# A change to a kernel

A Trainium2 kernel in raw Bass. Each change is traced through the code before it is run; then its result is given, and at the end why.

## The inputs

From the reference program:

~~~python
D_MODEL = 1024
BATCH = 1
SEQ = 256
DEPTH = 2
N_MIXERS = 2
SB_HEADS = 16
SB_HEAD_DIM = D_MODEL // SB_HEADS
Q_BLOCK = 128
D_RNN = (D_MODEL * 5) // 4
LRU_BLOCKS = 10
LRU_BLOCK_W = D_RNN // LRU_BLOCKS
CONV_W = 4
LRU_C = 8.0
D_FF = ((8 * D_MODEL // 3 + 127) // 128) * 128
N_SUB = 3
MACARON_W = 0.5
EPS = 1e-6
N_SB_LAYERS = (DEPTH + 1) // 2
N_LRU_LAYERS = DEPTH // 2
DEPTH_2 = 4
CHUNK = 64
N_MIXERS_2 = 3
MLA_HEADS = 16
QK_NOPE = 64
QK_ROPE = 32
V_HEAD = 64
Q_LORA = 384
KV_LORA = 256
ROPE_THETA = 10000.0
CONV_WIDTH = 31
POOL_WINDOWS = (2, 4, 8, 16)
POOL_GROUPS = len(POOL_WINDOWS)
D_FF_2 = 4 * D_MODEL
NORM_EPS = 1e-6
NEG_INF = -1e30
_first_inputs = second_inputs
_narrow_inputs = second_inputs
_drawn_inputs = setup_inputs
def setup_inputs(seed=0):
    out = dict(first_inputs(seed))
    for name, value in second_inputs(seed + 1).items():
        if name != "x":
            out[name + "_2"] = value
    return out
def setup_inputs(seed=0):
    import zlib
    import numpy as np
    out = dict(_drawn_inputs(seed))
    spreads = {}
    factors = {'lru_b_r': 4.537}
    for name, (base, spread) in spreads.items():
        noise = np.random.default_rng([zlib.crc32(name.encode()), seed]).standard_normal(out[name].shape)
        drawn = base * np.exp(spread * noise) if base else spread * noise
        out[name] = __import__('jax').numpy.asarray(drawn.astype(out[name].dtype))
    for name, factor in factors.items():
        out[name] = (out[name] * factor).astype(out[name].dtype)
    return out
~~~

## The kernel

This version passes the check below. Parts that the changes do not touch are left out, as marked.

~~~python
from contextlib import ExitStack
import numpy as np
import concourse.bass as bass
from concourse import mybir
F32 = mybir.dt.float32
F32R = mybir.dt.float32r
I32 = mybir.dt.int32
ALU = mybir.AluOpType
ACT = mybir.ActivationFunctionType
AX_X = mybir.AxisListType.X
P = 128
D = 1024
S = 256
KD = D // P
# ... lines 15 to 18 left out
HEADS, DH = 16, 64
NOPE, ROPE, VH = 64, 32, 64
QL, KVL = 384, 256
# ... lines 22 to 27 stand in the diff
MODC = 3 * D
CH = 2048
PC = CH // 2
RAWS = 4
# ... lines 32 to 34 left out
FIRSTS = 7
# ... lines 36 to 38 left out
    for name, count in shapes:
# ... lines 40 to 42 left out
class Counts:
    def __init__(self):
        self.n = {}
    def get(self, what):
        return self.n.get(what, 0)
    def add(self, what, by):
        self.n[what] = self.get(what) + by
    def next(self, what):
        self.add(what, 1)
        return self.get(what) - 1
# ... lines 53 to 56 left out
def tiles(pair, width=2):
# ... lines 58 to 61 left out
def build(nc, t, out, stop=None):
    ctx = ExitStack()
    def sb(name, shape, dt=F32):
        return ctx.enter_context(nc.sbuf_tensor(name, shape, dt))
    def sem(name):
        return ctx.enter_context(nc.semaphore(name))
    with ctx:
# ... lines 69 to 74 left out
        tmp = sb("tmp", [P, KD, S])
        a_hi = sb("a_hi", [P, KD, S], F32R)
        a_lo = sb("a_lo", [P, KD, S], F32R)
        sig = sb("sig", [P, 2, 2, S])
        ev = sb("ev", [P, 2, 2, S])
        ones = sb("ones", [P, P])
# ... lines 81 to 83 left out
        eps_col = sb("eps_col", [P, 1])
        lsp = sb("lsp", [P, 6, NB])
        rms = sb("rms", [P, 2, S])
        inv = sb("inv", [P, 2, S])
        rope = sb("rope", [P, S])
# ... lines 89 to 91 left out
        low = sb("low", [P, HEADS, 2])
        total = sb("total", [P, HEADS, 2])
        part = sb("part", [P, HEADS, 2])
# ... lines 95 to 105 left out
        ROW, NROW = param_rows(vec)
        vectors = {name: as_rows(t[name]) for name, _ in vec}
        for name, count in vec:
# ... lines 109 to 113 left out
        def col(name, i, n=1):
            return cols[:, ROW[name] + i:ROW[name] + i + n]
# ... lines 116 to 134 left out
        def two(buf, m):
            return buf[:, 2 * (m % 3):2 * (m % 3) + 2, :]
# ... lines 137 to 152 left out
        v = place([("ph", [P, KD, PP], F32), ("pa", [P, KD, PP], F32), ("pb", [P, KD, PP], F32), ("pp", [P, KD, S], F32)])
# ... lines 154 to 162 stand in the diff
        bk = ctx.enter_context(nc.psum_tensor("bk", [P, 8, 512], F32))
        landed = [sem(f"landed{i}") for i in range(RAWS)]
        hi_ready = sem("hi_ready")
        lo_ready = sem("lo_ready")
        piece_used = sem("piece_used")
        bank_free = [sem("bank_free0"), sem("bank_free1")]
# ... lines 169 to 174 left out
        sq_ready = sem("sq_ready")
        mean_done = sem("mean_done")
        rms_ready = sem("rms_ready")
# ... lines 178 to 198 left out
        ohi_ready = sem("ohi_ready")
# ... lines 200 to 221 left out
        rope_in = sem("rope_in")
# ... lines 223 to 240 stand in the diff
        pool_done = sem("pool_done")
# ... lines 242 to 253 left out
        dve_step = sem("dve_step")
        pool_step = sem("pool_step")
# ... lines 256 to 258 left out
        CHUNKS = {"ffn1": 34, "sb": 16, "lru": 16, "mla": 14, "ffn2": 32, "conv": 12, "pool": 1}
        WJOBS = {"ffn1": 13, "sb": 8, "lru": 7, "mla": 12, "ffn2": 10, "conv": 7, "pool": 2}
        PAIRS = {"ffn1": 11, "ffn2": 16}
        GROUPS = {"ffn1": 2, "sb": 1, "mla": 1, "ffn2": 1}
        stages, c, w, hid, grp = [], 0, 0, 0, 1
# ... lines 264 to 283 left out
        for st in stages:
# ... lines 285 to 288 left out
        def split(p):
            h = p % 2
            whole = [(lambda o: o, lambda r: r[:, h * PC:h * PC + PC])]
            st = [z for z in stages if 2 * z["c"] <= p][-1]
# ... lines 293 to 305 stand in the diff
                n, wide, at, cw = (2 - h) * 4, NOPE + ROPE, h * 8 * (NOPE + ROPE), P
                e = NOPE
# ... lines 308 to 313 left out
        def sq_pair(q):
            return (sig, ev)[q // 2][:, q % 2, :, :]
# ... lines 316 to 328 left out
        def is_free(eng, w, i=0):
            eng.wait_ge(bank_free[w % 2], w // 2 + 1 + i)
        def is_read(eng, w, i=0):
            eng.wait_ge(bank_free[w % 2], w // 2 + 2 + i)
        def is_done(eng, c, i=0):
            eng.wait_ge(piece_used, OPS + 2 * c + 8 * i)
        def job_banks(w, n=4, width=S):
            return bk[:, 4 * (w % 2):4 * (w % 2) + n, 0:width]
# ... lines 337 to 340 left out
        def _(sp):
# ... lines 342 to 347 left out
            def some(c, w, kt, n, col0, wide):
                chunk(c, w[kt * P:(kt + n) * P, col0:col0 + wide].rearrange("(k p) m -> p k m", p=P),
                      lambda r: r[:, 0:n * wide].rearrange("p (k m) -> p k m", m=wide))
# ... lines 351 to 368 left out
            for st in stages:
# ... lines 370 to 404 left out
                            plain(c + 16 + 8 * m + k, w2, 4 * k, 4, 512 * m)
# ... lines 406 to 418 stand in the diff
                    for b in range(8):
                        narrow(c + b, t["conv_w_pw1_2"][0], b // 2 * 256 + (1 - b % 2) * D)
                    for b in range(4):
                        plain(c + 8 + b, t["conv_w_pw2_2"][0], 4 * (b % 2), 4, 512 * (b // 2))
                elif st["kind"] == "pool":
                    sp.wait_ge(lo_ready, 2 * c + 2)
                    for kt in range(2):
                        sp.dma_start(raw[:, c % RAWS, kt * PC:(kt + 1) * PC].rearrange("p (g m) -> p g m", m=256),
                                     t["pool_w_2"][0].rearrange("g (k p) m -> k p g m", p=P)[kt])\
                            .then_inc(landed[c % RAWS] if kt else pool_landed, 16)
# ... lines 429 to 432 left out
        def _(pool):
# ... lines 434 to 448 left out
            def mod_next(g, r):
                if r < KD:
                    mod_load(g, r)
                elif g < LAST_GROUP:
                    mod_load(g + 1, 0)
# ... lines 454 to 492 left out
            pool.memset(rrow[:, 1, :], 1.0).then_inc(pool_step, 1)
            pool.wait_ge(pool_step, 2)
# ... lines 495 to 499 left out
            pool.affine_select(out=tri[:, :], in_=one1[:, :], compare_op=ALU.is_ge, fill=0.0, base=0,
# ... lines 501 to 518 stand in the diff
                if st["kind"] == "ffn2":
                    g, n = st["groups"], st["hid"]
# ... lines 521 to 528 left out
                    if g:
# ... lines 530 to 544 stand in the diff
                        if n - CONV_DVE >= DIAGS:
# ... lines 546 to 588 left out
        def _(act):
# ... lines 590 to 592 left out
            def pieces(a, b, i=0):
                for p in range(a, b):
                    c = p // 2
                    if p >= NPIECE or p - 1 in double:
                        continue
                    act.wait_ge(piece_used, p + 1 + 8 * i)
                    act.wait_ge(landed[c % RAWS], 16 * (c // RAWS + 1) + 16 * i)
                    if st_pool and p == 2 * st_pool[0]["c"]:
                        act.wait_ge(pool_landed, 16)
                    for o, r in split(p):
                        ins = act.activation(o(w_hi[:, p % OPS, :]), r(raw[:, c % RAWS, :]), ACT.Copy)
                    ins.then_inc(hi_ready, 2 if p in double else 1)
            def squares(src, dst, n):
                for q in range(0, n, 2):
                    b = min(q + 2, n)
                    act.activation(dst[:, q:b, :], src[:, q:b, :], ACT.Square).then_inc(sq_ready, b - q)
# ... lines 609 to 619 left out
            def root(w, scale=1.0):
                act.wait_ge(mean_done, k.next("mean") + 1)
                act.activation(rms[:, k.next("root") % 2, :], job_flat(w, S), ACT.Sqrt, bias=eps_col[:, 0:1], scale=scale).then_inc(rms_ready, 1)
# ... lines 623 to 639 left out
            def y_gated(g, w, f, scale=None, bias=None):
                act.activation(tmp[:, f, :], job_banks(w + f // 4)[:, f % 4, :], ACT.Identity, bias=0.0 if bias is None else bias(f),
                               scale=mv_g[:, g, f:f + 1] if scale is None else scale(f)).then_inc(yg_ready, 1)
# ... lines 643 to 651 left out
            def y_tail(g, w, c, b1=None, b2=None):
# ... lines 653 to 659 left out
                for f, sq in ((4, 1), (4, 0), (5, 1), (5, 0), (6, 1), (7, 1), (6, 0), (7, 0)):
                    if sq:
                        tile(f)
                        y_square(w, f, bias=b1)
                    else:
                        y_gated(g, w, f, bias=b2)
# ... lines 666 to 675 stand in the diff
            act.activation(cact[:, KD:2 * KD], col("c_2", 0, KD), ACT.Silu)
            act.activation(lsp[:, 0, :], col("lru_lambda", 0, NB), ACT.Abs).then_inc(cact_ready, 1)
            act.wait_ge(cact_ready, 1)
            act.activation(lsp[:, 1, :], lsp[:, 0, :], ACT.Exp, scale=-1.0).then_inc(cact_ready, 1)
            pieces(0, 2)
            for st in stages:
                p, c, w, g = 2 * st["c"], st["c"], st["w"], st["n"]
                if after(g) == "first":
# ... lines 684 to 687 left out
                    act.activation(rope[NOPE:P, :], rs[NOPE:P, 0, :], ACT.Sin).then_inc(rope_ready, 1)
# ... lines 689 to 702 left out
                if st["kind"] == "ffn2":
# ... lines 704 to 706 left out
                    with act.Fori(0, 4) as i:
                        for b in range(2):
# ... lines 709 to 711 left out
                            for e in range(2):
                                if e:
                                    is_read(act, w + b, i)
                                else:
                                    act.wait_ge(prod_ready, 8 * st["nth"] + 2 * i + b + 1)
# ... lines 717 to 719 left out
                    y_first(g, w + 8, c + 24)
# ... lines 721 to 766 stand in the diff
                            h = m - 2
# ... lines 768 to 776 stand in the diff
                    y_tail(g, w + 10, c + 14)
                elif st["kind"] == "conv":
                    with act.Fori(0, 2) as i:
                        for b in range(2):
                            pieces(p + 4 + 4 * b, p + 8 + 4 * b, i)
                            is_done(act, c + 1 + 2 * b, i)
                            for e in range(2):
                                ins = act.activation(sig[:, b, e, :], job_banks(w + b)[:, e, :], ACT.Sigmoid,
                                                     bias=cols[:, bass.ds(4 * i + ROW["conv_b_pw1_2"] + KD + 2 * b + e, 1)])
                            ins.then_inc(csig_ready, 1)
                    for n in range(CONV_DVE, KD):
                        act.wait_ge(dw_done, n - CONV_DVE + 1)
                        act.activation(cacc[:, n, :], job_banks(w + 4)[:, n - CONV_DVE, :], ACT.Identity,
                                       bias=col("conv_b_dw_2", n)).then_inc(conv_act, 1)
# ... lines 791 to 903 left out
        def _(pe):
# ... lines 905 to 918 left out
                def go(wh, wl, xh, xl, first, last):
                    for m in range(4):
                        o = job_banks(w)[:, m, :]
                        s = slice(P * m, P * m + P)
                        pe.matmul(o, wh[:, s], xh, start=first, stop=False)
                        pe.matmul(o, wh[:, s], xl, start=False, stop=False)
                        ins = pe.matmul(o, wl[:, s], xh, start=False, stop=last)
                    return ins
                return go
            def by_token(w):
                def go(wh, wl, xh, xl, first, last):
                    for b in range(2):
                        o = job_banks(w, 2, 512)[:, b, :]
                        s = slice(P * b, P * b + P)
                        pe.matmul(o, xh[:, s], wh, start=first, stop=False)
                        pe.matmul(o, xh[:, s], wl, start=False, stop=False)
                        ins = pe.matmul(o, xl[:, s], wh, start=False, stop=last)
                    return ins
# ... lines 937 to 989 left out
            def gate_up(c, w, i, second=None, act_from=None):
                is_free(pe, w, i)
                for q in range(4):
# ... lines 993 to 1004 left out
                    ins.then_inc(piece_used, 1)
                    if second is not None and q == 1:
                        second()
            def mean(w, src, n, ready=None):
                is_free(pe, w)
                for j in range(n):
                    if ready is not None:
                        ready(j)
                    else:
                        pe.wait_ge(sq_ready, k.next("sq") + 1)
                    ins = pe.matmul(job_flat(w, S), ones[:, :], src(j), start=(j == 0), stop=(j == n - 1))
                ins.then_inc(mean_done, 1)
# ... lines 1017 to 1028 stand in the diff
                    ins.then_inc(o_done, 1)
                if h == HEADS - 1:
                    k.add("oact", HEADS // 2)
# ... lines 1032 to 1063 left out
            for st in stages:
# ... lines 1065 to 1082 left out
                elif st["kind"] == "mla":
                    C = (lambda f: cn_hi[:, f, :], lambda f: cn_lo[:, f, :])
                    nc_ = 3 * st["nth"]
                    def by_columns(w, starts):
                        def go(p, r, f, xs, first, last):
                            wh, wl = (z[:, p % OPS, :] for z in (w_hi, w_lo))
                            xh, xl = (z(f) for z in xs)
                            for m, a in enumerate(starts(r)):
                                o = job_banks(w)[:, m, :]
                                pe.matmul(o, wh[:, a:a + P], xh, start=first, stop=False)
                                pe.matmul(o, wh[:, a:a + P], xl, start=False, stop=False)
# ... lines 1094 to 1100 stand in the diff
                            p = 2 * (c + 2 * n) + q
                            pe.wait_ge(lo_ready, 2 * RAWS + p + 1)
                            for r in range(2):
                                if n == 0:
# ... lines 1105 to 1130 stand in the diff
                            wh, wl = (z[:, (p + r) % OPS, :] for z in (w_hi, w_lo))
                            xh, xl = (z(3 + r) for z in C)
                            for m in range(4):
                                o, s = job_banks(j)[:, m, :], slice(P * m, P * m + P)
                                pe.matmul(o, wh[:, s], xh, start=(r == 0), stop=False)
                                pe.matmul(o, wh[:, s], xl, start=False, stop=False)
# ... lines 1137 to 1142 stand in the diff
                                xh, xl = (z(3 + r)[:, P * a:P * a + P] for z in C)
                                o = job_banks(j + 1, 2, 512)[:, a, :]
                                pe.matmul(o, xh, wh, start=(r == 0), stop=False)
# ... lines 1146 to 1167 stand in the diff
                            pe.wait_ge(pn_ready, m0 + h + 1)
                            if h >= 1:
# ... lines 1170 to 1182 stand in the diff
                elif st["kind"] == "conv":
# ... lines 1184 to 1297 left out
        def _(dve):
# ... lines 1299 to 1302 left out
            def own(ins):
                ins.then_inc(dve_step, 1)
                return k.next("step") + 1
            def own_wait(n):
                dve.wait_ge(dve_step, n)
            def pieces(a, b, i=0):
                for p in range(a, b):
                    c = p // 2
                    if p >= NPIECE or p - 1 in double:
                        continue
                    dve.wait_ge(hi_ready, p + 1 + 8 * i)
                    for o, r in split(p):
                        ins = dve.tensor_tensor(o(w_lo[:, p % OPS, :]), r(raw[:, c % RAWS, :]),
                                                o(w_hi[:, p % OPS, :].bitcast(F32)), ALU.subtract)
                    ins.then_inc(lo_ready, 2 if p in double else 1)
# ... lines 1318 to 1351 left out
            def inverse():
                s = k.get("rms") % 2
                dve.wait_ge(rms_ready, k.next("rms") + 1)
                own_wait(own(dve.reciprocal(inv[:, s, :], rms[:, s, :])))
                return inv[:, s, :]
# ... lines 1357 to 1384 left out
            def post(p):
                if p is not None:
                    pieces(p + 2, p + 3)
                iv = inverse()
                n = KD * k.next("posts")
                step = []
                for q in range(5):
                    if q < 4:
                        dve.wait_ge(yg_ready, n + 2 * q + 2)
                        step.append(own(dve.tensor_tensor(tmp[:, 2 * q:2 * q + 2, :], tmp[:, 2 * q:2 * q + 2, :],
                                                          iv.unsqueeze(1).to_broadcast([P, 2, S]), ALU.mult)))
                    if q:
# ... lines 1397 to 1407 stand in the diff
                    dve.wait_ge(h_ready, k.next("h") + 1)
                    dve.tensor_copy(a_hi[:, 2 * q:2 * q + 2, :], tmp[:, 2 * q:2 * q + 2, :]).then_inc(ln_hi, 1)
            def residual(w, c, m, g):
                for j in range(4):
# ... lines 1412 to 1416 left out
                    dve.scalar_tensor_tensor(out=x[:, f, :], in0=job_banks(w)[:, j, :],
                                             scalar=mv_g[:, g, f:f + 1], in1=x[:, f, :],
                                             op0=ALU.mult, op1=ALU.add).then_inc(x_ready, 1)
# ... lines 1420 to 1462 left out
            for st in stages:
# ... lines 1464 to 1473 left out
                if st["kind"] == "ffn2":
                    n = st["hid"]
                    def two_jobs(i):
                        for b in range(2):
# ... lines 1478 to 1480 left out
                            for e in range(2):
                                dve.wait_ge(sig_ready, n + 2 * b + e + 1 + 4 * i)
                                dve.wait_ge(hid_ready, n + 2 * b + e + 1 + 4 * i)
                                dve.tensor_tensor(ev[:, e, :, :], sig[:, e, :, :], sig[:, e, :, :], ALU.mult)\
                                    .then_inc(bank_free[(w + b) % 2] if e else prod_ready, 1)
# ... lines 1486 to 1488 left out
                    for u in range(8):
                        pieces(p + 36 + 4 * u, p + 39 + 4 * u - u // 7)
                        if st["groups"]:
                            mod_add(st["groups"][0], 4 + u // 2, u % 2)
                        if u < 7:
# ... lines 1494 to 1563 stand in the diff
                    dve.wait_ge(cu_zero, 1)
# ... lines 1565 to 1576 left out
                    step = {}
# ... lines 1578 to 1753 left out
~~~

## The check

Each version is built for the chip and then run in the instruction-level simulator with its race detector on. The run must end, and the outputs must be finite and agree with the reference within bounds. A version can fail by a data race, a semaphore race, a deadlock, NaN or inf, wrong values, a read of memory that it has not written, or a refusal by the build. The simulator fills memory that was never written with NaN and refuses most reads of bytes that still belong to an earlier tile. The race detector takes semaphore waits and drains, with what follows from them, as order. Queue order serves between TensorE's matmuls and transposes, except in the row-tile case below; on another engine it does not order a compute instruction's write after an earlier compute instruction's read, whatever the distance. It also counts as data races, when nothing orders them, two engines on one PSUM bank and 32-partition quadrant, reads included; two matmuls from different row tiles of one tiling mode into one bank and quadrant; and two Pool instructions in which different Q7 cores both read or both write the same 16 partitions, the cores being counted from each operand's start partition. A wait on an engine's compute instruction covers its earlier compute instructions. Most reads of SBUF or PSUM bytes last written under another tensor's name are refused, padding included.

## Change 1, to the kernel above

~~~diff
--- before.py
+++ after.py
@@ -22,6 +22,7 @@
 TAPS, WIDTH = 4, 31
 EPS = 1e-6
 NEG = -1e30
+HIDE = -2.0 ** 100
 WINDOWS = (2, 4, 8, 16)
 PADP = WINDOWS[-1]
 THETA = 10000.0
@@ -154,9 +155,9 @@
         ph, pa, pb, pp = (v[n] for n in ("ph", "pa", "pb", "pp"))
         v = place([("qf", [P, HEADS, S], F32), ("kf", [P, HEADS, S], F32), ("mvt", [P, 2, D], F32),
                    ("cn", [P, 5, S], F32), ("cn_hi", [P, 5, S], F32R), ("cn_lo", [P, 5, S], F32R),
-                   ("seen", [P, 384], F32)])
-        qf, kf, mvt, cn, cn_hi, cn_lo, seen = (
-            v[n] for n in ("qf", "kf", "mvt", "cn", "cn_hi", "cn_lo", "seen"))
+                   ("unseen", [1, 512], F32), ("unseen_r", [1, 512], F32R)])
+        qf, kf, mvt, cn, cn_hi, cn_lo, unseen, unseen_r = (
+            v[n] for n in ("qf", "kf", "mvt", "cn", "cn_hi", "cn_lo", "unseen", "unseen_r"))
         mp = place([("under_mp", [P, 2 * HEADS * S + 2 * D], F32), ("mp", [P, 6, 384], F32)])["mp"]
         mpt = tmp[:, 0:6, :].rearrange("p k s -> p (k s)").rearrange("p (n q) -> p n q", q=384)
         oout = place([("oout", [P, 2, D], F32)])["oout"]
@@ -223,18 +224,17 @@
         rope_arg = sem("rope_arg")
         rope_ready = sem("rope_ready")
         kv_done = sem("kv_done")
-        ckv_out = sem("ckv_out")
+        cq_out = sem("cq_out")
+        c_normed = sem("c_normed")
+        late_made = sem("late_made")
         nope_out = sem("nope_out")
         cnh_ready = sem("cnh_ready")
         cn_ready = sem("cn_ready")
         qf_ready = sem("qf_ready")
         kr_ready = sem("kr_ready")
-        seen_ready = sem("seen_ready")
         s_done = sem("s_done")
-        sm_ready = sem("sm_ready")
         low_ready = sem("low_ready")
         p_ready = sem("p_ready")
-        part_ready = sem("part_ready")
         pn_ready = sem("pn_ready")
         pt_done = sem("pt_done")
         pt_ready = sem("pt_ready")
@@ -293,13 +293,13 @@
             c = p // 2 - st["c"]
             if st["kind"] != "mla" or c >= 10:
                 return whole
-            if c >= 8:
+            if 4 <= c < 6:
                 return [(lambda o, e=e: o[:, 512 * e:512 * e + 512].rearrange("p (h x) -> p h x", x=NOPE),
                          lambda r, e=e: r[:, h * PC:h * PC + PC].rearrange("p (h x) -> p h x", x=NOPE + VH)
                          [:, :, NOPE * e:NOPE * e + NOPE]) for e in range(2)]
+            if 2 <= c < 4:
+                return [(lambda o: o[:, 0:2 * QL], lambda r: r[:, h * 2 * QL:(h + 1) * 2 * QL])]
             if c < 2:
-                return [(lambda o: o[:, 0:2 * QL], lambda r: r[:, h * 2 * QL:(h + 1) * 2 * QL])]
-            if c < 4:
                 n, wide, at, cw = 2, KVL + ROPE, h * 2 * (KVL + ROPE), KVL + 2 * ROPE
                 e = KVL
             else:
@@ -406,13 +406,13 @@
                 elif st["kind"] == "mla":
                     n = st["nth"]
                     for b in range(2):
-                        some(c + b, t["mla_w_dq_2"][n], 4 * b, 4, 0, QL)
+                        some(c + b, t["mla_w_dkv_2"][n], 4 * b, 4, 0, KVL + ROPE)
                     for b in range(2):
-                        some(c + 2 + b, t["mla_w_dkv_2"][n], 4 * b, 4, 0, KVL + ROPE)
+                        some(c + 2 + b, t["mla_w_dq_2"][n], 4 * b, 4, 0, QL)
+                    for b in range(2):
+                        some(c + 4 + b, t["mla_w_ukv_2"][n], 0, KVL // P, b * 1024, 1024)
                     for b in range(4):
-                        some(c + 4 + b, t["mla_w_uq_2"][n], 0, QL // P, b * 384, 384)
-                    for b in range(2):
-                        some(c + 8 + b, t["mla_w_ukv_2"][n], 0, KVL // P, b * 1024, 1024)
+                        some(c + 6 + b, t["mla_w_uq_2"][n], 0, QL // P, b * 384, 384)
                     for b in range(4):
                         plain(c + 10 + b, t["mla_w_o_2"][n], 4 * (b % 2), 4, 512 * (b // 2))
                 elif st["kind"] == "conv":
@@ -501,18 +501,6 @@
                                pattern=[[-1, P]], channel_multiplier=1).then_inc(consts, 1)
             if LAST_GROUP:
                 mod_load(1, 0)
-            def heads_low():
-                for m in range(HEADS // 2):
-                    if st["groups"] and m:
-                        mod_next(st["groups"][0], m)
-                    pool.wait_ge(part_ready, k.next("part") + 1)
-                    for e in range(2):
-                        for a in range(2):
-                            b = two(mp, m)[:, e, P * a:P + 2 * P * a]
-                            ins = pool.tensor_scalar(b, b, part[:, 2 * m + e, a:a + 1], None, ALU.mult)
-                    ins.then_inc(pn_ready, 1)
-                if st["groups"]:
-                    mod_next(st["groups"][0], KD)
             for st in stages:
                 if st["kind"] in ("mla", "conv", "pool", "lru"):
                     is_done(pool, st["c"])
@@ -530,15 +518,14 @@
                         for r in range(5, KD + 1):
                             mod_next(g[0], r)
                 elif st["kind"] == "mla":
-                    pool.memset(seen[:, :], 0.0).then_inc(pool_step, 1)
+                    pool.memset(unseen[:, :], 0.0).then_inc(pool_step, 1)
                     pool.wait_ge(pool_step, 3 + k.next("pstep"))
-                    pool.memset(seen[0:64, 64:P], NEG)
-                    pool.memset(seen[0:64, 320:384], NEG).then_inc(seen_ready, 1)
-                    for a, b in ((0, 2), (2, 3), (3, 5)):
-                        pool.wait_ge(cnh_ready, k.next("cn") + 1)
-                        pool.tensor_tensor(cn_lo[:, a:b, :], cn[:, a:b, :], cn_hi[:, a:b, :].bitcast(F32), ALU.subtract)\
-                            .then_inc(cn_ready, 1)
-                    heads_low()
+                    pool.memset(unseen[:, 0:64], 1.0)
+                    pool.memset(unseen[:, P + 64:2 * P], HIDE)
+                    pool.memset(unseen[:, P + 320:P + 384], HIDE).then_inc(late_made, 1)
+                    if st["groups"]:
+                        for r in range(1, KD + 1):
+                            mod_next(st["groups"][0], r)
                 elif st["kind"] == "conv":
                     pool.memset(cu[:, :, 0:WIDTH - 1], 0.0).then_inc(cu_zero, 1)
                     for n in range(CONV_DVE, KD):
@@ -666,10 +653,10 @@
                 root(w + 2)
                 act.wait_ge(yg_ready, KD * (nt + 1))
                 act.sem_inc(bank_free[(w + 1) % 2], 1)
-            def heads_out(n):
+            def heads_out(n, bank=4):
                 if n >= 0 and n % 2 == 0 and n // 2 < HEADS // 2:
                     act.wait_ge(o_done, k.next("o") + 1)
-                    act.activation(a_hi[:, n // 2, :], bk[:, 4 + n // 2 % 2, 0:S], ACT.Copy).then_inc(ohi_ready, 1)
+                    act.activation(a_hi[:, n // 2, :], bk[:, bank + n // 2 % 2, 0:S], ACT.Copy).then_inc(ohi_ready, 1)
             act.wait_ge(consts, 1)
             act.wait_ge(turn_read, 2)
             act.activation(cact[:, 0:KD], col("c", 0, KD), ACT.Silu)
@@ -721,46 +708,66 @@
                     pieces(p + 51, p + 67)
                     y_tail(g, w + 8, c + 32)
                 elif st["kind"] == "mla":
-                    pieces(p + 4, p + 8)
+                    nth = st["nth"]
+                    def c_high(a, b):
+                        act.wait_ge(c_normed, k.next("cn") + 1)
+                        act.activation(cn_hi[:, a:b, :], cn[:, a:b, :], ACT.Copy).then_inc(cnh_ready, 1)
+                    def c_root(bank, scale):
+                        act.wait_ge(mean_done, k.next("mean") + 1)
+                        act.activation(rms[:, k.next("root") % 2, :], bank, ACT.Sqrt, bias=eps_col[:, 0:1], scale=scale)\
+                            .then_inc(rms_ready, 1)
+                    pieces(p + 4, p + 6)
                     is_done(act, c + 2)
-                    act.activation(cn[:, 0:3, :], job_banks(w, 3), ACT.Copy).then_inc(bank_free[w % 2], 1)
-                    is_read(act, w)
-                    squares(cn[:, 0:2, :], sq_pair(0), 2)
-                    squares(cn[:, 2:3, :], sq_pair(1)[:, 0:1, :], 1)
-                    pieces(p + 8, p + 12)
+                    act.activation(sq_pair(0), job_banks(w, 2), ACT.Square).then_inc(sq_ready, 2)
+                    pieces(p + 6, p + 8)
+                    c_root(job_banks(w)[:, 3, :], D / KVL)
+                    pieces(p + 8, p + 10)
+                    c_high(3, 5)
+                    act.wait_ge(late_made, nth + 1)
+                    act.activation(unseen_r[:, :], unseen[:, :], ACT.Copy)
                     is_done(act, c + 4)
-                    act.activation(cn[:, 3:5, :], job_banks(w + 1, 2), ACT.Copy).then_inc(ckv_out, 1)
-                    act.wait_ge(ckv_out, st["nth"] + 1)
-                    squares(cn[:, 3:5, :], sq_pair(2), 2)
-                    root(w + 2, D / QL)
-                    root(w + 3, D / KVL)
-                    for b in range(4):
-                        pieces(p + 12 + 2 * b, p + 14 + 2 * b)
-                        is_done(act, c + 5 + b)
-                        act.activation(qf[0:NOPE, 4 * b:4 * b + 4, :], job_banks(w + 2 + b)[0:NOPE], ACT.Copy)\
-                            .then_inc(nope_out, 1)
+                    act.activation(sq_pair(1), job_banks(w + 1, 2), ACT.Square).then_inc(sq_ready, 2)
+                    act.activation(sq_pair(2)[:, 0, :], job_banks(w + 1)[:, 2, :], ACT.Square).then_inc(sq_ready, 1)
+                    act.activation(cn[:, 0:3, :], job_banks(w + 1, 3), ACT.Copy).then_inc(cq_out, 1)
+                    act.wait_ge(cq_out, nth + 1)
+                    act.sem_inc(bank_free[(w + 1) % 2], 1)
+                    pieces(p + 10, p + 12)
+                    c_root(job_banks(w + 1)[:, 3, :], D / QL)
                     for b in range(2):
-                        kv_job = w + 6 + 2 * b
-                        act.wait_ge(kv_done, 4 * st["nth"] + 2 * b + 1)
+                        kv_job = w + 2 + 2 * b
+                        act.wait_ge(kv_done, 4 * nth + 2 * b + 1)
                         for e in range(2):
                             ins = act.activation(kf[0:NOPE, 8 * b + e:8 * b + 8:2, :],
                                                  job_banks(kv_job)[NOPE * e:NOPE * e + NOPE], ACT.Copy)
                         ins.then_inc(bank_free[kv_job % 2], 1)
-                        act.wait_ge(kv_done, 4 * st["nth"] + 2 * b + 2)
+                        if b == 0:
+                            pieces(p + 12, p + 14)
+                        act.wait_ge(kv_done, 4 * nth + 2 * b + 2)
                         act.activation(mvt[:, :, 512 * b:512 * b + 512], job_banks(kv_job + 1, 2, 512), ACT.Copy)\
                             .then_inc(bank_free[(kv_job + 1) % 2], 1)
-                        pieces(p + 20 + 2 * b, p + 22 + 2 * b)
+                        if b == 0:
+                            c_high(0, 2)
+                            c_high(2, 3)
+                    pieces(p + 14, p + 16)
+                    for b in range(4):
+                        is_done(act, c + 7 + b)
+                        act.activation(qf[0:NOPE, 4 * b:4 * b + 4, :], job_banks(w + 6 + b)[0:NOPE], ACT.Copy)\
+                            .then_inc(nope_out, 1)
+                        pieces(p + 16 + 2 * b, p + 18 + 2 * b)
                     scale = (NOPE + ROPE) ** -0.5
                     o0 = k.get("o")
-                    act.wait_ge(qf_ready, 4 * st["nth"] + 4)
-                    m0 = HEADS // 2 * st["nth"]
+                    act.preload_act_table(ACT.Exp)
+                    m0 = HEADS // 2 * nth
                     for m in range(HEADS // 2 + 4):
                         if m < HEADS // 2:
                             act.wait_ge(low_ready, m0 + m + 1)
+                            if m >= 3:
+                                act.wait_ge(pt_done, m0 + m - 2)
                             for n in (2 * m, 2 * m + 1):
                                 for a in range(2):
-                                    s = two(mp, m)[:, n % 2, P * a:P + 2 * P * a]
-                                    ins = act.activation(s, s, ACT.Exp, bias=low[:, n, a:a + 1], scale=scale,
+                                    s = slice(P * a, P + 2 * P * a)
+                                    ins = act.activation(two(mp, m)[:, n % 2, s], bk[:, 2 * (m % 2) + n % 2, s], ACT.Exp,
+                                                         bias=low[:, n, a:a + 1], scale=scale,
                                                          accum_out=total[:, n, a:a + 1])
                             ins.then_inc(p_ready, 1)
                         if 2 <= m < HEADS // 2 + 2:
@@ -768,9 +775,9 @@
                             act.wait_ge(pt_done, m0 + h + 1)
                             if h >= 2:
                                 act.wait_ge(o_done, o0 + h - 1)
-                            act.activation(mpt[:, 2 * (h % 2):2 * (h % 2) + 2, :], bk[:, 2:4, 0:384], ACT.Copy)\
+                            act.activation(mpt[:, 2 * (h % 2):2 * (h % 2) + 2, :], bk[:, 4:6, 0:384], ACT.Copy)\
                                 .then_inc(pt_ready, 1)
-                        heads_out(2 * (m - 4))
+                        heads_out(2 * (m - 4), 6)
                     pieces(p + 24, p + 27)
                     y_first(g, w + 10, c + 12)
                     pieces(p + 27, p + 31)
@@ -1017,12 +1024,12 @@
                 k.add("root", 1)
             def y_mean(w):
                 mean(w, sq_of, KD)
-            def head_out(h, v, wt, ready):
+            def head_out(h, v, wt, ready, bank=4):
                 m, r = h // 2, slice(DH * (h % 2), DH * (h % 2) + DH)
                 pe.wait_ge(*ready)
                 if h % 2 == 0 and m >= 2:
                     pe.wait_ge(oact_ready, k.get("oact") + m - 1)
-                o = bk[r, 4 + m % 2, :]
+                o = bk[r, bank + m % 2, :]
                 pe.matmul(o[:, 0:S], v[:, 0, DH * h:DH * h + DH], wt[:, 0:S], start=True, stop=False)
                 ins = pe.matmul(o[:, P:S], v[:, 1, DH * h:DH * h + DH], wt[:, S:384], start=False, stop=True)
                 if h % 2:
@@ -1094,7 +1101,13 @@
                                 ins = pe.matmul(o, wl[:, a:a + P], xh, start=False, stop=last)
                             return ins
                         return go
-                    for n, (width, starts) in enumerate(((QL, (0, P, 2 * P)), (KVL + 2 * ROPE, (0, P, KVL - NOPE)))):
+                    nth = st["nth"]
+                    def c_mean(bank, src):
+                        for j, s in enumerate(src):
+                            pe.wait_ge(sq_ready, k.next("sq") + 1)
+                            ins = pe.matmul(bank, ones[:, :], s, start=(j == 0), stop=(j == len(src) - 1))
+                        ins.then_inc(mean_done, 1)
+                    for n, (width, starts) in enumerate(((KVL + 2 * ROPE, (0, P, KVL - NOPE)), (QL, (0, P, 2 * P)))):
                         is_free(pe, w + n)
                         go = by_columns(w + n, lambda r: [r * width + a for a in starts])
                         for q in range(4):
@@ -1105,26 +1118,13 @@
                                     pe.wait_ge(*act_in(2 * q + r))
                                 ins = go(p, r, 2 * q + r, A, q == 0 and r == 0, q == 3 and r == 1)
                             ins.then_inc(piece_used, 1)
+                            if n and q == 0:
+                                c_mean(job_banks(w)[:, 3, :], [sq_pair(0)[:, j, :] for j in range(2)])
                         turned()
-                    mean(w + 2, lambda j: sq_pair(j // 2)[:, j % 2, :], 3)
-                    mean(w + 3, lambda j: sq_pair(2)[:, j, :], 2)
-                    for b in range(4):
-                        is_free(pe, w + 2 + b)
-                        if b == 1:
-                            pe.wait_ge(rms_ready, k.get("root"))
-                        go = by_columns(w + 2 + b, lambda r: [r * 512 + P * m for m in range(4)])
-                        for q in range(2):
-                            p = 2 * (c + 4 + b) + q
-                            if b == 0:
-                                pe.wait_ge(cn_ready, nc_ + q + 1)
-                            pe.wait_ge(lo_ready, 2 * RAWS + p + 1)
-                            for r in range(2 - q):
-                                ins = go(p, r, 2 * q + r, C, q == 0 and r == 0, q == 1)
-                            ins.then_inc(piece_used, 1)
-                    pe.wait_ge(cn_ready, nc_ + 3)
+                    pe.wait_ge(cn_ready, nc_ + 1)
                     for b in range(2):
-                        p = 2 * (c + 8 + b)
-                        j = w + 6 + 2 * b
+                        p = 2 * (c + 4 + b)
+                        j = w + 2 + 2 * b
                         is_free(pe, j)
                         for r in range(2):
                             pe.wait_ge(lo_ready, 2 * RAWS + p + r + 1)
@@ -1137,6 +1137,8 @@
                                 ins = pe.matmul(o, wl[:, s], xh, start=False, stop=(r == 1))
                         ins.then_inc(kv_done, 1)
                         is_free(pe, j + 1)
+                        if b == 0:
+                            c_mean(job_banks(w + 1)[:, 3, :], [sq_pair(1 + j // 2)[:, j % 2, :] for j in range(3)])
                         for a in range(2):
                             for r in range(2):
                                 wh, wl = (z[:, (p + r) % OPS, 512:] for z in (w_hi, w_lo))
@@ -1146,22 +1148,35 @@
                                 pe.matmul(o, xh, wl, start=False, stop=False)
                                 ins = pe.matmul(o, xl, wh, start=False, stop=(r == 1))
                         ins.then_inc(kv_done, 1)
-                        pe.wait_ge(kv_done, 4 * st["nth"] + 2 * b + 2)
+                        pe.wait_ge(kv_done, 4 * nth + 2 * b + 2)
                         pe.sem_inc(piece_used, 2)
+                    for b in range(4):
+                        is_free(pe, w + 6 + b)
+                        go = by_columns(w + 6 + b, lambda r: [r * 512 + P * m for m in range(4)])
+                        for q in range(2):
+                            p = 2 * (c + 6 + b) + q
+                            if b == 0:
+                                pe.wait_ge(cn_ready, nc_ + q + 2)
+                            pe.wait_ge(lo_ready, 2 * RAWS + p + 1)
+                            for r in range(2 - q):
+                                ins = go(p, r, 2 * q + r, C, q == 0 and r == 0, q == 1)
+                            ins.then_inc(piece_used, 1)
                     for j in (w + 8, w + 9):
                         is_read(pe, j)
-                    pe.wait_ge(qf_ready, 4 * st["nth"] + 4)
-                    pe.wait_ge(kr_ready, st["nth"] + 1)
-                    m0 = HEADS // 2 * st["nth"]
+                    pe.wait_ge(qf_ready, 4 * nth + 4)
+                    pe.wait_ge(kr_ready, nth + 1)
+                    m0 = HEADS // 2 * nth
                     for m in range(HEADS // 2 + 3):
                         if m < HEADS // 2:
                             if m >= 2:
-                                pe.wait_ge(sm_ready, m0 + m - 1)
-                            r = slice(0, NOPE + ROPE)
+                                pe.wait_ge(p_ready, m0 + m - 1)
                             for e in range(2):
-                                n, o = 2 * m + e, bk[:, 6 * (m % 2) + e, :]
-                                pe.matmul(o[:, 0:P], qf[r, n, 0:P], kf[r, n, 0:P], start=True, stop=True)
-                                ins = pe.matmul(o[:, P:384], qf[r, n, P:S], kf[r, n, :], start=True, stop=True)
+                                n, o = 2 * m + e, bk[:, 2 * (m % 2) + e, 0:384]
+                                pe.matmul(o, unseen_r[:, 0:P], unseen_r[:, P:512], start=True, stop=True)
+                                pe.matmul(o[:, 0:P], qf[:, n, 0:P], kf[:, n, 0:P], start=False, stop=True,
+                                          skip_group_check=True)
+                                ins = pe.matmul(o[:, P:384], qf[:, n, P:S], kf[:, n, :], start=False, stop=True,
+                                                skip_group_check=True)
                             ins.then_inc(s_done, 1)
                         if 2 <= m < HEADS // 2 + 2:
                             h = m - 2
@@ -1170,13 +1185,13 @@
                                 pe.wait_ge(pt_ready, m0 + h)
                             for e in range(2):
                                 for a in range(3):
-                                    ins = pe.transpose(bk[:, 2 + e, P * a:P * a + P],
+                                    ins = pe.transpose(bk[:, 4 + e, P * a:P * a + P],
                                                        two(mp, h)[:, e, P * a:P * a + P], ident[:, :])
                             ins.then_inc(pt_done, 1)
                         if m >= 3:
                             h = m - 3
                             for e in range(2):
-                                head_out(2 * h + e, mvt, mpt[:, 2 * (h % 2) + e, :], (pt_ready, m0 + h + 1))
+                                head_out(2 * h + e, mvt, mpt[:, 2 * (h % 2) + e, :], (pt_ready, m0 + h + 1), 6)
                     pe.wait_ge(oact_ready, k.get("oact"))
                     job(c + 10, w + 10, 0, A, 0, KD, None)
                     job(c + 12, w + 11, 0, A, 0, KD, None, tail=w + 12)
@@ -1397,11 +1412,11 @@
                         r = slice(2 * q - 2, 2 * q)
                         own_wait(step[q - 1])
                         dve.tensor_tensor(x[:, r, :], x[:, r, :], tmp[:, r, :], ALU.add).then_inc(x_ready, 2)
-            def heads_out(n):
+            def heads_out(n, bank=4):
                 if n >= 0 and n % 2 == 0 and n // 2 < HEADS // 2:
                     m = n // 2
                     dve.wait_ge(ohi_ready, k.next("ohi") + 1)
-                    dve.tensor_tensor(a_lo[:, m, :], bk[:, 4 + m % 2, 0:S], a_hi[:, m, :].bitcast(F32),
+                    dve.tensor_tensor(a_lo[:, m, :], bk[:, bank + m % 2, 0:S], a_hi[:, m, :].bitcast(F32),
                                       ALU.subtract).then_inc(oact_ready, 1)
             def act_high():
                 for q in range(4):
@@ -1494,70 +1509,82 @@
                             pieces(p + 39 + 4 * u, p + 40 + 4 * u)
                     post(p + 64)
                 elif st["kind"] == "mla":
-                    pieces(p + 4, p + 12)
-                    def rotate(src, a, b, last):
-                        n = src.shape[1]
-                        tab = lambda r: rope[r, :].unsqueeze(1).to_broadcast([ROPE, n, S])
-                        C_, S_ = slice(NOPE, NOPE + ROPE), slice(NOPE + ROPE, P)
-                        own(dve.tensor_tensor(a, src[C_], tab(C_), ALU.mult))
-                        dve.tensor_tensor(b, src[S_], tab(S_), ALU.mult).then_inc(*last)
-                    dve.wait_ge(ckv_out, st["nth"] + 1)
+                    nth, grp = st["nth"], st["groups"]
+                    def unit(u):
+                        if grp:
+                            mod_add(grp[0], u // 2, u % 2)
+                    def c_norm(name, first, count, src, last=None):
+                        iv = inverse()
+                        for j in range(count):
+                            ins = dve.scalar_tensor_tensor(
+                                out=cn[:, first + j, :], in0=src(j), scalar=col(name, count * nth + j),
+                                in1=iv, op0=ALU.mult, op1=ALU.mult)
+                            if j % 2 or j == count - 1:
+                                ins.then_inc(c_normed, 1)
+                        if last is not None:
+                            dve.wait_ge(c_normed, k.get("cn") + 1)
+                            dve.sem_inc(*last)
+                    def c_low(a, b):
+                        dve.wait_ge(cnh_ready, k.next("cn") + 1)
+                        dve.tensor_tensor(cn_lo[:, a:b, :], cn[:, a:b, :], cn_hi[:, a:b, :].bitcast(F32), ALU.subtract)\
+                            .then_inc(cn_ready, 1)
+                    R, S_ = slice(NOPE, NOPE + ROPE), slice(NOPE + ROPE, P)
+                    pieces(p + 4, p + 6)
+                    is_done(dve, c + 2)
                     dve.wait_ge(rope_ready, 1)
-                    R = slice(NOPE, NOPE + ROPE)
-                    a, b_, kr = ev[R, 1, 0:1, :], ev[R, 1, 1:2, :], sig[R, 1, 1:2, :]
-                    rotate(job_banks(w + 1)[:, 2:3, :], a, b_, (bank_free[(w + 1) % 2], 1))
-                    own_wait(k.get("step"))
-                    is_read(dve, w + 1)
-                    own_wait(own(dve.tensor_tensor(kr, a, b_, ALU.add)))
-                    dve.tensor_copy(kf[R, :, :], kr.to_broadcast([ROPE, HEADS, S])).then_inc(kr_ready, 1)
-                    for a0, name, first, count in (("q", "mla_q_norm_g_2", 0, 3), ("kv", "mla_kv_norm_g_2", 3, 2)):
-                        iv = inverse()
-                        step = []
-                        for j in range(count):
-                            step.append(own(dve.scalar_tensor_tensor(
-                                out=cn[:, first + j, :], in0=cn[:, first + j, :], scalar=col(name, count * st["nth"] + j),
-                                in1=iv, op0=ALU.mult, op1=ALU.mult)))
-                        own_wait(step[-1])
-                        for j in range(0, count, 2):
-                            e = min(j + 2, count)
-                            dve.tensor_copy(cn_hi[:, first + j:first + e, :], cn[:, first + j:first + e, :])\
-                                .then_inc(cnh_ready, 1)
+                    a, b_, kr = ev[R, 1, 0, :], ev[R, 1, 1, :], ev[:, 0, 1:2, :]
+                    dve.tensor_tensor(a, job_banks(w)[R, 2, :], rope[R, :], ALU.mult)
+                    own_wait(own(dve.tensor_tensor(b_, job_banks(w)[S_, 2, :], rope[S_, :], ALU.mult)))
+                    dve.tensor_tensor(kr[R, 0, :], a, b_, ALU.add)
+                    kr_step = own(dve.tensor_tensor(kr[S_, 0, :], a, b_, ALU.add))
+                    pieces(p + 6, p + 8)
+                    c_norm("mla_kv_norm_g_2", 3, 2, lambda j: job_banks(w)[:, j, :], (bank_free[w % 2], 1))
+                    c_low(3, 5)
+                    own_wait(kr_step)
+                    dve.tensor_copy(kf[NOPE:P, :, :], kr[NOPE:P].to_broadcast([P - NOPE, HEADS, S])).then_inc(kr_ready, 1)
+                    pieces(p + 8, p + 10)
+                    unit(0)
+                    pieces(p + 10, p + 12)
+                    unit(1)
+                    dve.wait_ge(cq_out, nth + 1)
+                    c_norm("mla_q_norm_g_2", 0, 3, lambda j: cn[:, j, :])
+                    c_low(0, 2)
+                    c_low(2, 3)
+                    pieces(p + 12, p + 14)
+                    unit(2)
+                    pieces(p + 14, p + 16)
                     for b in range(4):
-                        pieces(p + 12 + 2 * b, p + 14 + 2 * b)
-                        dve.wait_ge(nope_out, 4 * st["nth"] + b + 1)
-                        if b:
-                            dve.wait_ge(qf_ready, 4 * st["nth"] + b)
-                        rotate(job_banks(w + 2 + b), tmp[R, 0:4, :], tmp[R, 4:8, :], (bank_free[(w + b) % 2], 1))
-                        own_wait(k.get("step"))
-                        is_read(dve, w + 2 + b)
-                        dve.tensor_tensor(qf[R, 4 * b:4 * b + 4, :], tmp[R, 0:4, :], tmp[R, 4:8, :], ALU.add)\
+                        unit(3 + b)
+                        dve.wait_ge(nope_out, 4 * nth + b + 1)
+                        dve.tensor_tensor(qf[NOPE:P, 4 * b:4 * b + 4, :], job_banks(w + 6 + b)[NOPE:P],
+                                          rope[NOPE:P, :].unsqueeze(1).to_broadcast([P - NOPE, 4, S]), ALU.mult)\
                             .then_inc(qf_ready, 1)
-                    pieces(p + 20, p + 24)
-                    dve.wait_ge(seen_ready, st["nth"] + 1)
-                    m0 = HEADS // 2 * st["nth"]
+                        dve.wait_ge(qf_ready, 4 * nth + b + 1)
+                        dve.sem_inc(bank_free[(w + b) % 2], 1)
+                        pieces(p + 16 + 2 * b, p + 18 + 2 * b)
+                    m0 = HEADS // 2 * nth
                     for m in range(HEADS // 2 + 4):
                         if m < HEADS // 2:
                             dve.wait_ge(s_done, m0 + m + 1)
-                            if m >= 3:
-                                dve.wait_ge(pt_done, m0 + m - 2)
-                            dve.tensor_tensor(two(mp, m), bk[:, 6 * (m % 2):6 * (m % 2) + 2, 0:384],
-                                              seen[:, :].unsqueeze(1).to_broadcast([P, 2, 384]), ALU.add)\
-                                .then_inc(sm_ready, 1)
-                            dve.wait_ge(sm_ready, m0 + m + 1)
                             for a in range(2):
                                 ins = dve.tensor_reduce(top[:, 2 * m:2 * m + 2, a:a + 1],
-                                                        two(mp, m)[:, :, P * a:P + 2 * P * a], AX_X, ALU.max)
+                                                        bk[:, 2 * (m % 2):2 * (m % 2) + 2, P * a:P + 2 * P * a], AX_X, ALU.max)
                             own_wait(own(ins))
                             dve.tensor_scalar(low[:, 2 * m:2 * m + 2, :], top[:, 2 * m:2 * m + 2, :],
                                               -(NOPE + ROPE) ** -0.5, None, ALU.mult).then_inc(low_ready, 1)
+                        heads_out(2 * (m - 4), 6)
                         if 1 <= m <= HEADS // 2:
-                            dve.wait_ge(p_ready, m0 + m)
-                            dve.reciprocal(part[:, 2 * m - 2:2 * m, :], total[:, 2 * m - 2:2 * m, :])\
-                                .then_inc(part_ready, 1)
-                            if st["groups"]:
-                                for h in range(2):
-                                    mod_add(st["groups"][0], m - 1, h)
-                        heads_out(2 * (m - 4))
+                            h = m - 1
+                            dve.wait_ge(p_ready, m0 + h + 1)
+                            own_wait(own(dve.reciprocal(part[:, 2 * h:2 * h + 2, :], total[:, 2 * h:2 * h + 2, :])))
+                            for e in range(2):
+                                for a in range(2):
+                                    s = two(mp, h)[:, e, P * a:P + 2 * P * a]
+                                    ins = dve.tensor_scalar(s, s, part[:, 2 * h + e, a:a + 1], None, ALU.mult)
+                            ins.then_inc(pn_ready, 1)
+                            unit(6 + m)
+                    if grp:
+                        unit(15)
                     pieces(p + 24, p + 30)
                     post(p + 28)
                 elif st["kind"] == "conv":
~~~

### Trace

1. Hunks in order.
 - `HIDE` is added, and `seen` gives way to `unseen` and `unseen_r`.
 - Semaphores `cq_out`, `c_normed` and `late_made` are added; `ckv_out`, `seen_ready`, `sm_ready` and `part_ready` go.
 - `split` and the loads are reordered to dkv (c, c+1), dq (c+2, c+3), ukv (c+4, c+5), uq (c+6..c+9).
 - Pool loses `heads_low` and the `cn_lo` work and builds the mask row.
 - ACT squares from PSUM, makes `cn_hi` and exponentiates from PSUM.
 - PE gets `c_mean` into bank 3, the new job order, a mask matmul, K=128 scores, transposes in banks 4,5 and head outputs in 6,7.
 - DVE normalises, makes `cn_lo`, forms rope products, scales probabilities and spreads the `unit` calls.

2. Do the reordered weights match `split`? For c<2, two tiles of 288 are widened to 320. For 2<=c<4, 768 columns are copied. For 4<=c<6, each half is one K tile of ukv. Chunks 6..9 take the uq branch: half 0 holds 8 groups of 96 and half 1 holds 4. PE uses widths 320 and 384, and starts (0,128,192) place rope at rows 64:96 and its partner at 96:128. They match.

3. Does placement overlap badly? `qf`, `kf` and `mvt` end at 16384+16384+8192 = 40960. `cn` spans 40960..46080, `cn_hi` ..51200, `cn_lo` ..56320, `unseen` 56320..58368, `unseen_r` ..60416. `mp` spans 40960..50176, over `cn` and `cn_hi` only. The first `mp` write follows `low_ready`, hence `s_done`, hence PE's last `cn_hi` read and DVE's `c_low`. The mask rows stay intact. Growth is 2560 bytes; the total cannot be formed.

4. Is the mask the old one? The stationary row is 1 at 0:64 and 0 at 64:128. The moving row holds HIDE at outputs 64:128 and 320:384, the same cells as the old `seen`. Pool waits after the full memset before the disjoint ones. ACT waits `late_made` at nth+1. PE reads after later ACT increments that reach it through `qf_ready`. The first matmul has start=True over 0:384; the Trainium skill's PSUM page says such a write sets the bits, so the two start=False matmuls add. 2^100 is a power of two, and exp of roughly -1e29 is 0, not NaN. The K=1 matmul starts at row 0, as the K=128 matmul does, so two different row tiles of one mode are not met.

5. Is the rope algebra kept? `qf[64:128]` holds q·cos and partner·sin, and `kf[64:128]` holds the rotated key twice, so the sum equals the old product. All 128 rows are written: 0:64 by ACT, 64:128 by DVE. In the key products both inputs start at 64 or both at 96; both adds read partitions 64:96. `kr` is `ev[:,0,1]`, while the third q square goes to `ev[:,0,0]`; they are disjoint.

6. `c_normed`: kv count 2 increments once (j=1), q count 3 twice (j=1, 2). ACT waits 3nth+1, +2, +3. Does DVE's `k.get("cn") + 1` go stale on nth=1? `c_low` calls `k.next("cn")` three times per stage, giving 4 on the second. The count is right. PE waits `nc_`+1 for kv and +2, +3 for q, matching `c_low` order.

7. Banks of job w: ACT squares 0,1, DVE reads 2, PE writes the mean in 3, ACT roots 3. DVE reads 0,1 only after `rms_ready`, then waits and frees. For job w+1, ACT squares, copies, waits `cq_out`, then frees. PE puts the q mean in bank 3 after `is_free(w+3)`, and job w+3 uses banks 0,1 only. The next bank-3 write there is w+7, past ACT's later mvt frees of w+3 and w+5, which follow its root. No collision.

8. Free counts: w by DVE; w+1..w+5 by ACT; w+6..w+9 by DVE. Each job frees once. A DVE increment and an ACT one on one semaphore are separated by PE passing `is_free` and producing the next job. Consecutive increments are therefore ordered.

9. Deadlock in the front part? PE piece 4 precedes the kv mean; ACT has squared after pieces 0..3 and roots after piece 7. Job w+2 needs the DVE free and pieces 8,9, which DVE makes after `c_low(3,5)`. ACT's `c_high(3,5)` comes before its q work. The q mean needs w+2 done and ACT's free of w+1. `kv_done` moves through 1..4, and ACT's mvt copy precedes `c_high(0,2)`, so w+5 is not blocked. For uq, pieces 12..15 exist before jobs w+6,7, and 16.. follow each job. It progresses.

10. Head loop. m=0: scores banks 0,1; m=1: banks 2,3; m=2 waits `p_ready` 1, after DVE's max and ACT's exp. m=3: ACT reuses mp slot 0 after `pt_done` 1. m=4: DVE waits `ohi_ready` for head pair 0. ACT needs pair 2 transposed, which needs `pn_ready` 3, given by DVE at m=3. PE gives `o_done` 1 at its m=3. No cycle arises. Last: `pn_ready` 8 at DVE m=8, outputs at PE m=10, `heads_out` at m=11. Before job w+10 PE waits `oact_ready` for all, and `pn_ready` 8 covers every exp read.

11. Do the moved `unit` calls add up? 0,1,2, then 3..6, 7..14 and 15: sixteen, with Pool loading r=1..8. That matches the old 8×2. The body of `mod_add` is left out.

12. PE's `mean` did `k.add("root", 1)` and `c_mean` does not. Does that weaken a wait? The printed `rms_ready` wait on PE is removed with it. Its guarded overwrite is closed by step 7. Any other use would lie in left-out lines, and nothing printed rests on it.

13. Rms slots: kv root then q root alternate, and DVE's `inverse` follows the same order. The ACT rewrite of a slot comes after dependent PE work. PE's `sq_ready` count stays 2+3=5.

14. No fault follows from the printed lines. The riskiest access is the q mean written into bank 3 of a job already freed; `is_free(pe, j + 1)` and ACT's order of root before its mvt frees close it. The forecast is a pass, with residual risk in the unprinted root count and `mod_add`.

Verdict before the run: it passes the check (chance of passing: 77 in 100).

### Result

The version passed the check. It also gave the right result on a Trainium2 chip.

## Why change 1 passed

A near version failed with a data race:

~~~text
RaceCondition: Single-core race (core 0)
WRITE(sig) without proper synchronization with prior op READ(sig) which is DVE instruction #931, but this WRITE is only synchronized with DVE instructions through #929.
Prior Instruction I-22951 : DVE TensorCopy wait:S[dve_step]>=102 out=[dt.float32@kf_80_set+262144:[[4096, 64], [1, 4096]]] in=[dt.float32@sig_set+66304:[[1024, 64], [0, 16], [1, 256]]]  update:S[kr_ready]++1
Current Instruction I-3774 : ACT Activation out=[dt.float32@sig_set+512:[[1024, 128], [1, 512]]] in=[dt.float32@bk_set:[[4096, 128], [512, 2], [1, 256]], 0, 1, 0] func=ActivationFunctionType.Square  update:S[sq_ready]+=2
~~~

From that version to this one:

~~~diff
--- before.py
+++ after.py
@@ -1533,5 +1533,5 @@
                     is_done(dve, c + 2)
                     dve.wait_ge(rope_ready, 1)
-                    a, b_, kr = ev[R, 1, 0, :], ev[R, 1, 1, :], sig[:, 1, 1:2, :]
+                    a, b_, kr = ev[R, 1, 0, :], ev[R, 1, 1, :], ev[:, 0, 1:2, :]
                     dve.tensor_tensor(a, job_banks(w)[R, 2, :], rope[R, :], ALU.mult)
                     own_wait(own(dve.tensor_tensor(b_, job_banks(w)[S_, 2, :], rope[S_, :], ALU.mult)))
~~~

The easiest place to break is the scratch that holds the rotated key. DVE writes `kr` and reads it late, in `dve.tensor_copy(kf[NOPE:P, :, :], ...)`, after `c_norm` and `c_low(3, 5)`. ACT meanwhile goes on to the q squares: its `is_done(act, c + 4)` follows PE's first two jobs, and PE waits for `kr_ready` only before the scores. Nothing printed orders those squares after the copy, so only the addresses can keep them apart.

`sq_pair(1)` is `sig[:, 1, :, :]` and `sq_pair(2)[:, 0, :]` is `ev[:, 0, 0, :]`. This version puts `kr` in `ev[:, 0, 1:2, :]`, and `a` and `b_` in `ev[R, 1, ...]`, which none of the squares touches.

The near version used `sig[:, 1, 1:2, :]`. Its message shows this: the read at `sig_set+66304` is partition 64, element 768, which is `sig[64:128, 1, 1, :]`. The Square writes 512 elements from element 512, all of `sig[:, 1]`. ACT was synchronised only through DVE #929, and the copy is #931.

The rule, that a write needs synchronisation with an earlier read on another engine, comes from the task's check and the message.

The trace in hindsight. The forecast was right. Step 5 decided it: "the third q square goes to `ev[:,0,0]`; they are disjoint". It did not say that the copy and the squares are unordered, so that this placement is the sole protection. Step 14 named the q mean in bank 3 as the riskiest access. That closure holds, but the near run shows that the `kr` scratch was the tighter place.

Steps 11 and 12 rested on left-out lines for `mod_add` and other uses of the root count. The result settles both for this build and input. It also settles that the placement of step 3 fits: seen was 1536 bytes, the two new rows take 4096, and that layout's growth is 2560.

To carry over. When squares or other results are moved between engines and a scratch value is read late, list every slice that the other engine writes before any wait covers that read, and check by element offset that the scratch lies outside them.
